# A change to a kernel

A Trainium2 kernel in raw Bass. Each change is traced through the code before it is run; then its result is given, and at the end why.

## The inputs

From the reference program:

~~~python
D_MODEL = 1024
BATCH = 1
SEQ = 512
DEPTH = 2
CHUNK = 64
QBLK = 128
FOX_HEADS = 8
FOX_HEAD_DIM = 64
FOX_WIDTH = FOX_HEADS * FOX_HEAD_DIM
DIFF_HEADS = 4
DIFF_HEAD_DIM = 64
DIFF_V_DIM = 2 * DIFF_HEAD_DIM
DIFF_WIDTH = DIFF_HEADS * DIFF_V_DIM
DIFF_QK_WIDTH = DIFF_HEADS * 2 * DIFF_HEAD_DIM
MIX_WIDTH = FOX_WIDTH + DIFF_WIDTH
IN_COLS = 3 * FOX_WIDTH + FOX_HEADS + 2 * DIFF_QK_WIDTH + DIFF_WIDTH
D_FF = 4 * D_MODEL
N_BUCKETS = 32
MAX_DISTANCE = 128
NORM_EPS = 1e-5
SUBLN_EPS = 1e-5
FORGET_BIAS_INIT = 4.0
kernel_name = "hymba_fox_diffattn_sqrelu_trunk"
_drawn_inputs = setup_inputs
def setup_inputs(seed: int = 0) -> dict:
    key = jax.random.key(seed)
    ks = jax.random.split(key, 16)
    nrm = jax.random.normal
    f32 = jnp.float32
    return {
        "x": nrm(ks[0], (BATCH, SEQ, D_MODEL), f32),
        "w_in": nrm(ks[1], (DEPTH, D_MODEL, IN_COLS), f32) * D_MODEL ** -0.5,
        "b_f": FORGET_BIAS_INIT + 0.1 * nrm(ks[2], (DEPTH, FOX_HEADS), f32),
        "lambda_q1": 0.1 * nrm(ks[3], (DEPTH, DIFF_HEAD_DIM), f32),
        "lambda_k1": 0.1 * nrm(ks[4], (DEPTH, DIFF_HEAD_DIM), f32),
        "lambda_q2": 0.1 * nrm(ks[5], (DEPTH, DIFF_HEAD_DIM), f32),
        "lambda_k2": 0.1 * nrm(ks[6], (DEPTH, DIFF_HEAD_DIM), f32),
        "subln_g": 1.0 + 0.02 * nrm(ks[7], (DEPTH, DIFF_V_DIM), f32),
        "w_out": nrm(ks[8], (DEPTH, MIX_WIDTH, D_MODEL), f32) * MIX_WIDTH ** -0.5,
        "norm_attn_g": 1.0 + 0.02 * nrm(ks[9], (DEPTH, D_MODEL), f32),
        "norm_mlp_g": 1.0 + 0.02 * nrm(ks[10], (DEPTH, D_MODEL), f32),
        "w_mlp_in": nrm(ks[11], (DEPTH, D_MODEL, D_FF), f32) * D_MODEL ** -0.5,
        "w_mlp_out": nrm(ks[12], (DEPTH, D_FF, D_MODEL), f32) * D_FF ** -0.5,
        "rel_bias_table": 0.5 * nrm(ks[13], (N_BUCKETS, DIFF_HEADS), f32),
        "final_norm_g": 1.0 + 0.02 * nrm(ks[14], (D_MODEL,), f32),
    }
def setup_inputs(seed=0):
    import zlib
    import numpy as np
    out = dict(_drawn_inputs(seed))
    spreads = {}
    factors = {'b_f': 57.48, 'subln_g': 4.457, 'final_norm_g': 8.363, 'norm_mlp_g': 4.686}
    for name, (base, spread) in spreads.items():
        noise = np.random.default_rng([zlib.crc32(name.encode()), seed]).standard_normal(out[name].shape)
        drawn = base * np.exp(spread * noise) if base else spread * noise
        out[name] = __import__('jax').numpy.asarray(drawn.astype(out[name].dtype))
    for name, factor in factors.items():
        out[name] = (out[name] * factor).astype(out[name].dtype)
    return out
~~~

## The kernel

This version passes the check below. Parts that the changes do not touch are left out, as marked.

~~~python
import math
from contextlib import ExitStack
import concourse.bass as bass
from concourse import mybir
F32 = mybir.dt.float32
F32R = mybir.dt.float32r
BF16 = mybir.dt.bfloat16
ACT = mybir.ActivationFunctionType
ALU = mybir.AluOpType
P = 128
D = 1024
S = 512
DEPTH = 2
FF = 4 * D
KT = D // P
HK = KT // 2
TT = S // P
HD = 64
FOX_HEADS = 8
DIFF_HEADS = 4
WIDTH = 512
N_BUCKETS = 32
CHUNK = 64
EPS = 1e-5
BIG = 1e30
COLS = 256
PK = 4
RING = 4
BIAS_L = 640
GROUPS = FF // D
GROUP_UNITS = 16
DIFF_V = 8
FOX_IN = 12
OUT_DIFF = 24
OUT_FOX = 32
MLP = 40
UNITS = MLP + GROUPS * GROUP_UNITS
PIECES = 96
GM, GN, SUBG, BF, LINIT, LSUB, LQ, WFF = 0, 8, 16, 17, 18, 19, 20, 20 + 4 * HD
NPAR = WFF + KT * FOX_HEADS
DIFF_STEPS, FOX_STEPS = 16, 32
STEPS = DIFF_STEPS + FOX_STEPS
SUBMAPS = 64
DRAIN = 4
PRS = 4
PRIMED = 4
POOL_PIECES = range(16, 32)
TAKEN = KT
NEWTON_STEPS, GATE_STEPS, LAM_STEPS, SUB_STEPS = 3, 4, 5, 4
def bank_of(u):
    return u % 2 if DIFF_V <= u < OUT_FOX else u % 4
def last_in_bank(u):
    if u < 4 or u >= MLP:
        return u - 4
    return max(i for i in range(u) if bank_of(i) == bank_of(u))
def first_piece(u):
    if u < OUT_DIFF:
        return u // 2 * 2
    if u < MLP:
        return OUT_DIFF + (u - OUT_DIFF) // 2
    return (u - (MLP - 32)) // 2 * 2
def pieces_after(u):
    if u % 2 == 0:
        return []
    n = first_piece(u) + RING
    return [n] if OUT_DIFF <= u < MLP else [n, n + 1]
def splits(layer, n, g=0):
    own = POOL_PIECES.stop - POOL_PIECES.start
    if n in POOL_PIECES:
        return layer * own + n - POOL_PIECES.start + 1
    return layer * (PIECES - own) + GROUP_UNITS * g + n + 1 - (own if n >= POOL_PIECES.stop else 0)
def share(i, turns, chunks):
    return range(i * chunks // turns, (i + 1) * chunks // turns)
def units_ending(i, turns, units, per_unit):
    return [u for n, u in enumerate(units) if (n + 1) * per_unit - 1 in share(i, turns, len(units) * per_unit)]
def is_stacked(u):
    return u < OUT_DIFF and u % FOX_IN < 8
def stack_turn(i, turns, units, per_unit):
    now, before = (units_ending(j, turns, units, per_unit) for j in (i, i - 1))
    return [(u, 2, 4) for u in before if is_stacked(u) and u % FOX_IN >= 4] + [(u, 0, 2) for u in now if is_stacked(u)]
def submaps_of(s):
    if s < DIFF_STEPS:
        return [(2 * s + i, 2 * (s // 4) + i) for i in range(2)]
    return [(SUBMAPS // 2 + s - DIFF_STEPS, (s - DIFF_STEPS) // 4)]
def finished_tile(s):
    if s < DIFF_STEPS + DRAIN:
        return (s - DRAIN) // 4 if s >= DRAIN and (s - DRAIN) % 4 == 3 else None
    return None
def fox_tile(s):
    s -= DIFF_STEPS + DRAIN
    return DIFF_HEADS + s // 8 if s >= 0 and s % 8 == 7 else None
def has_scores(i, diff, lead):
    return i + lead < DIFF_STEPS + 2 if diff else i + lead < FOX_STEPS
def tile_after(s, diff):
    return finished_tile(s) if diff else fox_tile(s)
def turn_order():
    order = []
    for diff, first, count in ((True, 0, DIFF_STEPS), (False, DIFF_STEPS, FOX_STEPS)):
        for s in range(first, first + count + DRAIN):
            if s < first + count:
                order.append(("step", s))
            if tile_after(s, diff) is not None:
                order.append(("tile", tile_after(s, diff)))
    return order
TURNS = turn_order()
TURN_OF = {t: i for i, t in enumerate(TURNS)}
DIFF_TURNS, FOX_TURNS = DIFF_STEPS + DRAIN, FOX_STEPS + DRAIN
def build(nc, x_d, w_d, par_d, g0_d, gf_d, const_d, tab_d, onehot_d, out_d):
    with ExitStack() as ctx:
        cursor = [(nc.sbuf_base + 31) // 32 * 32]
        def sb(name, shape, dt=F32, at=None):
            size = 2 if dt == BF16 else 4
            for n in shape[1:]:
                size *= n
            place[name] = cursor[0] if at is None else at
            t = nc.alloc_sbuf_tensor_at(name, shape, dt, offset=place[name])
            if at is None:
                cursor[0] += (size + 31) // 32 * 32
            return t
        def sem(name):
            return ctx.enter_context(nc.semaphore(name))
# ... lines 122 to 130 left out
        fq = sb("fq", [P, 8, S])
# ... lines 132 to 134 left out
        def tiles_of(*spots):
            return [place[name] + 4 * S * t for name, tiles in spots for t in tiles]
        def act_tiles(*tiles):
            return [(name, [t]) for t in tiles for name in ("act_hi", "act_lo")]
# ... lines 139 to 141 left out
        fox_queries = tiles_of(("fq", range(8)))
# ... lines 143 to 156 left out
        gf = sb("gf", [P, KT])
# ... lines 158 to 175 left out
        bank = [ctx.enter_context(nc.psum_tensor(f"bank{i}", [P, S], F32)) for i in range(8)]
        SB, TB, OB = 2, 4, 6
        slip_scratch = nc.dram_tensor("slip_scratch", (DIFF_HEADS, P * BIAS_L), F32).ap()
        bias_scratch = nc.dram_tensor("bias_scratch", (P, DIFF_HEADS * S), F32).ap()
        decay_scratch = nc.dram_tensor("decay_scratch", (1, FOX_HEADS * S), F32).ap()
# ... lines 181 to 183 left out
        g0_in, gf_in = sem("g0_in"), sem("gf_in")
        x_in = [sem(f"x_in{i}") for i in range(4)]
# ... lines 186 to 193 left out
        w_hi_ready, w_lo_ready = sem("w_hi_ready"), sem("w_lo_ready")
        w_hi_pool, w_lo_pool = sem("w_hi_pool"), sem("w_lo_pool")
        unit_done = sem("unit_done")
        unit_taken = sem("unit_taken")
        t_ready = sem("t_ready")
        hid_hi, hid_sq = sem("hid_hi"), sem("hid_sq")
        x_ready, x_hi, x_sq = sem("x_ready"), sem("x_hi"), sem("x_sq")
        acc_step = sem("acc_step")
        ss_ready = sem("ss_ready")
        ln_ready, rexp_ready = sem("ln_ready"), sem("rexp_ready")
        newton = sem("newton")
        r_ready = sem("r_ready")
# ... lines 206 to 225 left out
        pt_fox, pt_diff = sem("pt_fox"), sem("pt_diff")
        pv_ready = sem("pv_ready")
        o_out = sem("o_out")
        o_sq = sem("o_sq")
        sub_step, sub_ln, sub_exp, sub_ready = sem("sub_step"), sem("sub_ln"), sem("sub_exp"), sem("sub_ready")
        mix_hi, mix_lo = sem("mix_hi"), sem("mix_lo")
        fin_ready = sem("fin_ready")
        block = ctx.enter_context(nc.Block())
        def mix_tile(n):
            return HK + n if n < DIFF_HEADS else n - DIFF_HEADS
        def query_tiles(s, m):
            if s < DIFF_STEPS:
                return *stacked["diff"][m], dv, slice(s // 4 * P, s // 4 * P + P)
            return *stacked["fox"][m], fv, slice(m * HD, m * HD + HD)
        def scratch(u):
            return scr[:, u % 2, :] if u < FOX_IN else fv[:, 2 + u % 2, :]
        def stack_parts(u):
            parts, i = [], u % FOX_IN
            for m in (2 * (i % 4), 2 * (i % 4) + 1):
                q, k_hi, k_lo = stacked["diff" if u < FOX_IN else "fox"][m]
                own, other = (slice(0, HD), slice(HD, P))[::1 if m % 2 == 0 else -1]
                if i < 4:
                    parts.append((own, q[own, :], q[own, :], q[other, :]))
                else:
                    parts += [(own, k_hi[own, :], k_hi[rows, :], k_lo[rows, :]) for rows in (own, other)]
            return parts
        def stack_count(layer, u, n):
            i = u % FOX_IN
            return 48 * layer + u // FOX_IN * 24 + (2 * i if i < 4 else 8 + 4 * (i - 4)) + n
        def wait_split(engine, layer, n, g=0):
            if n in POOL_PIECES:
                engine.wait_ge(w_lo_pool, splits(layer, n))
            else:
                engine.wait_ge(w_lo_ready, splits(layer, n, g) + PRIMED)
        @block.sync
        def _(sp):
            def piece(layer, n, slot):
                sp.dma_start(raw[:, slot, :], w_d[bass.ds(layer * PIECES + n, 1), :, :].rearrange("o p c -> (o p) c")
                             ).then_inc(raw_in[slot], 16)
            def some_pieces(layer, a, b):
                for n in range(a, b):
                    wait_split(sp, layer, n - RING)
                    piece(layer, n, n % RING)
            def rings(layer, a, b):
                with sp.Fori(a // RING, b // RING) as ring:
                    for i in range(RING):
                        sp.wait_ge(w_lo_ready, splits(layer, a) + PRIMED + RING * ring + i - RING - a)
                        piece(layer, RING * ring + i, i)
            def head_bias(h):
                sp.dma_start(bias[:, h % 2, :], bias_scratch[:, h * S:(h + 1) * S]).then_inc(bias_in[h % 2], 16)
            with sp.Fori(0, DEPTH) as layer:
                for n in range(RING):
                    sp.wait_ge(w_lo_ready, splits(layer, n))
                    if n in (1, 2):
                        sp.wait_ge(x_in[2 * n - 1], 16)
                    piece(layer, n, n)
                sp.wait_ge(unit_taken, layer * UNITS + TAKEN)
                sp.dma_start(par[:], par_d[bass.ds(layer, 1), :, :].rearrange("o p c -> (o p) c")).then_inc(par_in, 16)
                rings(layer, RING, 12)
                sp.wait_ge(bias_saved, 16)
                head_bias(0)
                head_bias(1)
                some_pieces(layer, 12, 16)
                sp.wait_ge(decay_ready, layer + 1)
                sp.dma_start(decay_scratch[0].rearrange("(h s) -> h s", h=FOX_HEADS), scr[0:FOX_HEADS, 0, :]
                             ).then_inc(decay_out, 16)
                sp.wait_ge(decay_out, 16 * layer + 16)
                sp.dma_start(scr[:].rearrange("p h s -> p (h s)"), decay_scratch[:, 0:2 * S].broadcast_to((P, 2 * S))
                             ).then_inc(decay_in, 16)
                some_pieces(layer, 16, 20)
                sp.wait_ge(score_out, SUBMAPS * layer + 8)
                head_bias(2)
                some_pieces(layer, 20, 22)
                sp.wait_ge(score_out, SUBMAPS * layer + 16)
                head_bias(3)
                some_pieces(layer, 22, 30)
                sp.wait_ge(unit_done, UNITS * layer + OUT_DIFF)
                for a, b in ((2, 4), (4, FOX_HEADS)):
                    sp.dma_start(decay[:, a - 2:b - 2, :].rearrange("p h s -> p (h s)"),
                                 decay_scratch[:, a * S:b * S].broadcast_to((P, (b - a) * S))
                                 ).then_inc(decay_rest[a // 4], 16)
                some_pieces(layer, 30, 36)
                rings(layer, 36, PIECES)
            for m in range(KT):
                sp.wait_ge(fin_ready, m + 1)
                sp.dma_start(out_d[:, m, :], fq[:, m, :]).then_inc(out_sent, 16)
            sp.wait_ge(out_sent, 16 * KT)
        @block.tensor
        def _(pe):
            def products(out, stationary, moving, first, last):
                (s_hi, s_lo), (m_hi, m_lo) = stationary, moving
                nc.tensor.matmul(out, s_hi, m_hi, start=first, stop=False)
                nc.tensor.matmul(out, s_hi, m_lo, start=False, stop=False)
                return nc.tensor.matmul(out, s_lo, m_hi, start=False, stop=last)
            def weights(su, kk, cols):
                slot = (first_piece(su) + kk // PK) % RING
                return w_hi[:, slot, kk % PK, cols], w_lo[:, slot, kk % PK, cols]
            def wait_bank(layer, u, before):
                pe.wait_ge(unit_taken, layer * UNITS + before + 1 + TAKEN)
            def one_k(layer, g, su, kk, act, kts):
                hi, lo = act
                if su % 2 == 0 and kk % PK == 0:
                    wait_split(pe, layer, first_piece(su) + kk // PK, g)
                cols = slice(su % 2 * P, su % 2 * P + P)
                return products(bank[bank_of(su)][:], weights(su, kk, cols), (hi[:, kts[kk], :], lo[:, kts[kk], :]),
                                kk == 0, kk == len(kts) - 1)
            def unit(layer, g, su, act, kts=range(KT), tile_wait=None):
                wait_bank(layer, su, last_in_bank(su) + GROUP_UNITS * g)
                for kk in range(len(kts)):
                    if tile_wait:
                        tile_wait(kk)
                    last = one_k(layer, g, su, kk, act, kts)
                    if kk == len(kts) - 1:
                        last.then_inc(unit_done, 1)
                    yield
            def side_by_side(layer, g, units, act, kts, tile_wait, before_last=None):
                for su in units:
                    wait_bank(layer, su, last_in_bank(su) + GROUP_UNITS * g)
                    for kk in range(len(kts) - 1):
                        if su == units[0]:
                            tile_wait(kk)
                        one_k(layer, g, su, kk, act, kts)
                if before_last:
                    before_last()
                tile_wait(len(kts) - 1)
                for su in units:
                    one_k(layer, g, su, len(kts) - 1, act, kts).then_inc(unit_done, 1)
            def v_unit(layer, u):
                wait_bank(layer, u, last_in_bank(u))
                for i in range(2):
                    tok = slice((2 * (u % 2) + i) * P, (2 * (u % 2) + i + 1) * P)
                    for kk in range(KT):
                        if u % 2 == 0 and i == 0 and kk % PK == 0:
                            wait_split(pe, layer, first_piece(u) + kk // PK)
                        last = products(bank[bank_of(u)][:, i * COLS:(i + 1) * COLS],
                                        (xg_hi[:, kk, tok], xg_lo[:, kk, tok]), weights(u, kk, slice(0, COLS)),
                                        kk == 0, kk == KT - 1)
                        if i == 1 and kk == KT - 1:
                            last.then_inc(unit_done, 1)
                        if kk % 2:
                            yield
            def whole(chunks):
                for _ in chunks:
                    pass
            def sum_of_squares(n_tiles):
                pe.wait_ge(const_in, 16 * 3)
                pe.wait_ge(x_sq, n_tiles)
                nc.tensor.matmul(bank[OB][:], ones[:], sq[:], start=True, stop=True).then_inc(ss_ready, 1)
# ... lines 374 to 387 left out
            def wait_transpose_bank(layer, t):
                if t >= 2:
                    kind, n = TURNS[t - 2]
                    if kind == "tile":
                        pe.wait_ge(mix_lo, 8 * layer + n + 1)
                    elif n < DIFF_STEPS:
                        pe.wait_ge(pt_diff, DIFF_STEPS * layer + n + 1)
                    else:
                        pe.wait_ge(pt_fox, FOX_STEPS * layer + n - DIFF_STEPS + 1)
            def transpose_probs(layer, s):
                c, t = submaps_of(s)[0][0], TURN_OF["step", s]
                wait_transpose_bank(layer, t)
                if s < DIFF_STEPS:
                    pe.wait_ge(mixed_maps, DIFF_STEPS * layer + s + 1)
                else:
                    pe.wait_ge(exp_ready, SUBMAPS * layer + c + 1)
                for i in range(s % 4 + 1):
                    cols = slice(i * P, (i + 1) * P)
                    last = nc.tensor.transpose(bank[TB + t % 2][:, cols], pr[:, c % PRS, cols], ident[:])
                last.then_inc(turn_ready, 1)
# ... lines 408 to 422 left out
            def transpose_outputs(layer, n):
                t = TURN_OF["tile", n]
                wait_transpose_bank(layer, t)
                if n < DIFF_HEADS:
                    pe.wait_ge(sub_ready, DIFF_HEADS * layer + n + 1)
                else:
                    pe.wait_ge(o_out, STEPS * layer + DIFF_STEPS + 8 * (n - DIFF_HEADS) + 8)
                for i in range(TT):
                    last = nc.tensor.transpose(bank[TB + t % 2][:, i * P:(i + 1) * P], outq[:, n % 2, i, :], ident[:])
                last.then_inc(turn_ready, 1)
# ... lines 433 to 458 left out
            with pe.Fori(0, DEPTH) as layer:
# ... lines 460 to 482 left out
                def fox_in():
                    for u in range(FOX_IN, FOX_IN + 8):
                        yield from unit(layer, 0, u, xg)
                    for u in range(FOX_IN + 8, OUT_DIFF):
                        yield from v_unit(layer, u)
                attention(layer, 0, DIFF_STEPS, 1, fox_in(), 12 * KT)
                def out_diff():
                    for u in range(OUT_DIFF, OUT_FOX):
                        yield from unit(layer, 0, u, act, range(HK, KT), lambda kk: pe.wait_ge(mix_lo, 8 * layer + kk + 1))
# ... lines 492 to 497 left out
                def mlp_group(g, first):
                    side_by_side(layer, g, (MLP, MLP + 1), xg, range(KT),
                                 lambda kk: pe.wait_ge(unit_taken, layer * UNITS + OUT_FOX + kk + 1 + TAKEN),
                                 (lambda: sum_of_squares(16 * layer + 2 * KT)) if first else None)
                    for u in range(MLP + 2, MLP + 8):
                        whole(unit(layer, g, u, xg))
                    side_by_side(layer, g, (MLP + 8, MLP + 9), act, range(KT), lambda kk: pe.wait_ge(
                        unit_taken, layer * UNITS + MLP + GROUP_UNITS * g + kk + 1 + TAKEN))
                    for u in range(MLP + 10, MLP + 16):
                        whole(unit(layer, g, u, act))
# ... lines 508 to 512 left out
        def _(act):
            def piece(layer, n, g=0):
                slot = n % RING
                act.wait_ge(raw_in[slot], 16 * (layer * (PIECES // RING) + g * (GROUP_UNITS // RING) + n // RING + 1))
                nc.scalar.activation(w_hi[:, slot, :, :].rearrange("p k c -> p (k c)"), raw[:, slot, :], ACT.Copy
                                     ).then_inc(w_hi_ready, 1)
            def pieces(layer, u, g=0, last=False):
                todo = [n for n in pieces_after(u) if n not in POOL_PIECES and not (last and n >= 32 + GROUP_UNITS)]
                if todo:
                    act.wait_ge(unit_done, layer * UNITS + GROUP_UNITS * g + u + 1)
                for n in todo:
                    piece(layer, n, g)
            def scaled_x(m, count, gains):
                act.wait_ge(x_ready, count)
                nc.scalar.activation(xg_hi[:, m, :], x[:, m, :], ACT.Copy, scale=par[:, gains + m:gains + m + 1]).then_inc(x_hi, 1)
            def stack_high(layer, u, first, end):
                act.wait_ge(unit_taken, layer * UNITS + u + 1 + TAKEN)
                for own, _, hi, _ in stack_parts(u)[first:end]:
                    nc.scalar.activation(hi, scratch(u)[own, :], ACT.Copy).then_inc(stack_hi, 1)
            def rsqrt_of_sum(n):
                act.wait_ge(ss_ready, n)
                nc.scalar.activation(scr[:, 0, :], bank[OB][:], ACT.Ln, scale=1.0 / D, bias=eps[:]).then_inc(ln_ready, 1)
                act.wait_ge(ln_ready, n)
                nc.scalar.activation(scr[:, 0, :], scr[:, 0, :], ACT.Exp, scale=-0.5).then_inc(rexp_ready, 1)
            def softmax(layer, s):
                for c, _ in submaps_of(s):
                    n = (s % 4 + 1) * P
                    act.wait_ge(score_out, SUBMAPS * layer + c + 1)
                    nc.scalar.activation(pr[:, c % PRS, 0:n], pr[:, c % PRS, 0:n], ACT.Exp, scale=-1.0,
                                         bias=neg_max[:, c % 16:c % 16 + 1], accum_out=sums[:, c % 16:c % 16 + 1]
                                         ).then_inc(exp_ready, 1)
# ... lines 544 to 559 left out
            def mixed_hi(layer, n):
                t = TURN_OF["tile", n]
                act.wait_ge(turn_ready, len(TURNS) * layer + t + 1)
                src, dst = bank[TB + t % 2][:], act_hi[:, mix_tile(n), :]
                if n < DIFF_HEADS:
                    nc.scalar.activation(dst, src, ACT.Copy, scale=subg[:]).then_inc(mix_hi, 1)
                else:
                    nc.scalar.activation(dst, src, ACT.Copy).then_inc(mix_hi, 1)
            def sublayer_rsqrt(layer, n):
                act.wait_ge(sub_step, SUB_STEPS * (DIFF_HEADS * layer + n) + 1)
                nc.scalar.activation(rv[:, 1, :], rv[:, 0, :], ACT.Ln).then_inc(sub_ln, 1)
                act.wait_ge(sub_ln, DIFF_HEADS * layer + n + 1)
                nc.scalar.activation(rv[:, 1, :], rv[:, 1, :], ACT.Exp, scale=-0.5).then_inc(sub_exp, 1)
# ... lines 573 to 598 left out
            for i in range(4):
                act.dma_start(x[:, 2 * i:2 * i + 2, :], x_d[:, 2 * i:2 * i + 2, :]).then_inc(x_in[i], 16)
            act.dma_start(ones[:], const_d[2]).then_inc(const_in, 16)
            act.dma_start(ident[:], const_d[0]).then_inc(const_in, 16)
            act.dma_start(dk[:, 3, 0:P], const_d[1]).then_inc(const_in, 16)
            act.dma_start(gf[:], gf_d).then_inc(gf_in, 16)
            act.wait_ge(g0_in, 16)
            flat = fq[:].rearrange("p a b -> p (a b)")
            for h in range(DIFF_HEADS):
                if h:
                    scaled_x(2 * h - 2, 2 * h - 1, GN)
                    scaled_x(2 * h - 1, 2 * h, GN)
                for i, (a, b) in enumerate(((0, S), (S, BIAS_L))):
                    act.wait_ge(tab_ready, 2 * h + i + 1)
                    nc.scalar.activation(flat[:, h * BIAS_L + a:h * BIAS_L + b], bank[2 * h + i][:, 0:b - a], ACT.Copy,
                                         scale=-1.0).then_inc(tab_used, 1)
            scaled_x(KT - 2, KT - 1, GN)
            act.wait_ge(setup, 1)
            with act.Fori(0, DEPTH) as layer:
                piece(layer, 0)
                piece(layer, 1)
                scaled_x(KT - 1, 16 * layer + KT, GN)
                piece(layer, 2)
                piece(layer, 3)
                rsqrt_of_sum(2 * layer + 1)
                act.wait_ge(par_in, 16 * layer + 16)
                nc.scalar.activation(wff_hi[:], par[:, WFF:NPAR].rearrange("p (k c) -> p k c", c=FOX_HEADS), ACT.Copy
# ... lines 626 to 646 left out
                def mlp_group(g, first, last):
                    for i in range(8):
                        if first and i == 0:
                            rsqrt_of_sum(2 * layer + 2)
                        act.wait_ge(t_ready, 32 * layer + 8 * g + i + 1)
                        nc.scalar.activation(act_hi[:, i, :], scr[:, i % 2, :], ACT.Square).then_inc(hid_hi, 1)
                        pieces(layer, MLP + i, g, last)
                    for i in range(8, 16):
                        if last and i < 15:
                            scaled_x(i - 8, 16 * layer + 2 * KT + i - 8 + 1, GN)
                        pieces(layer, MLP + i, g, last)
                mlp_group(0, True, False)
                with act.Fori(1, GROUPS - 1) as g:
                    mlp_group(g, False, False)
                mlp_group(GROUPS - 1, False, True)
            rsqrt_of_sum(2 * DEPTH + 1)
        @block.vector
        def _(dve):
            V = nc.vector
            def piece(layer, n, g=0):
                slot = n % RING
                dve.wait_ge(w_hi_ready, splits(layer, n, g))
                V.tensor_tensor(w_lo[:, slot, :, :].rearrange("p k c -> p (k c)"), raw[:, slot, :],
                                w_hi[:, slot, :, :].rearrange("p k c -> p (k c)").bitcast(F32), ALU.subtract
                                ).then_inc(w_lo_ready, 1)
            def pieces(layer, u, g=0, last=False):
                for n in pieces_after(u):
                    if n not in POOL_PIECES and not (last and n >= 32 + GROUP_UNITS):
                        piece(layer, n, g)
            def x_low(m, count, gains):
                dve.wait_ge(x_hi, count)
                V.scalar_tensor_tensor(xg_lo[:, m, :], x[:, m, :], par[:, gains + m:gains + m + 1], xg_hi[:, m, :].bitcast(F32),
                                       ALU.mult, ALU.subtract).then_inc(unit_taken, 1)
            def norm_factor(n):
                dve.wait_ge(ss_ready, n)
                dve.wait_ge(rexp_ready, n)
                r0, t = scr[:, 0, :], scr[:, 1, :]
                V.tensor_scalar(t, bank[OB][:], 1.0 / D, EPS, ALU.mult, ALU.add).then_inc(newton, 1)
                dve.wait_ge(newton, NEWTON_STEPS * (n - 1) + 1)
                V.tensor_tensor(t, t, r0, ALU.mult).then_inc(newton, 1)
                dve.wait_ge(newton, NEWTON_STEPS * (n - 1) + 2)
                V.scalar_tensor_tensor(t, t, -0.5, r0, ALU.mult, ALU.mult).then_inc(newton, 1)
                dve.wait_ge(newton, NEWTON_STEPS * n)
                V.scalar_tensor_tensor(r[:], t, 1.5, r0, ALU.add, ALU.mult).then_inc(r_ready, 1)
                dve.wait_ge(r_ready, n)
            def left(layer, u):
                dve.wait_ge(unit_done, layer * UNITS + u + 1)
            def take_input(layer, u):
                left(layer, u)
# ... lines 696 to 700 left out
                else:
# ... lines 702 to 704 left out
                    for half in range(2):
                        tt = 2 * (u % 2) + half
                        last = V.tensor_scalar(v[:, tt, c0:c0 + COLS], ps[:, half * COLS:(half + 1) * COLS],
                                               rcol[:, tt:tt + 1], None, ALU.mult)
                last.then_inc(unit_taken, 1)
            def stack_low(layer, u, first, end):
                parts = stack_parts(u)[first:end]
                dve.wait_ge(stack_hi, stack_count(layer, u, first + len(parts)))
                for own, hi, _, lo in parts:
                    V.tensor_tensor(lo, scratch(u)[own, :], hi.bitcast(F32), ALU.subtract).then_inc(stack_lo, 1)
            def take_output(layer, u):
                left(layer, u)
                m = (u - OUT_DIFF) % 8
                add = V.tensor_tensor(x[:, m, :], bank[bank_of(u)][:], x[:, m, :], ALU.add)
                if u < OUT_FOX:
                    add.then_inc(unit_taken, 1)
                else:
                    add.then_inc(x_ready, 1)
                    x_low(m, 16 * layer + KT + m + 1, GM)
# ... lines 724 to 743 left out
            def reciprocals(layer, s):
                c, n = submaps_of(s)[0][0], len(submaps_of(s))
                dve.wait_ge(exp_ready, SUBMAPS * layer + c + n)
                V.reciprocal(rsum[:, c % 16:c % 16 + n], sums[:, c % 16:c % 16 + n]).then_inc(rsum_ready, 1)
            def combine(layer, s):
                c, n = submaps_of(s)[0][0], (s % 4 + 1) * P
                dve.wait_ge(rsum_ready, STEPS * layer + s + 1)
                V.tensor_scalar(wgt[:, s % 4:s % 4 + 1], sums[:, c % 16:c % 16 + 1], rsum[:, c % 16 + 1:c % 16 + 2], nlam[:],
                                ALU.mult, ALU.mult).then_inc(wgt_ready, 1)
                dve.wait_ge(wgt_ready, DIFF_STEPS * layer + s + 1)
                first, second = pr[:, c % PRS, 0:n], pr[:, c % PRS + 1, 0:n]
                V.scalar_tensor_tensor(first, second, wgt[:, s % 4:s % 4 + 1], first, ALU.mult, ALU.add).then_inc(mixed_maps, 1)
            def mixed_low(layer, n):
                dve.wait_ge(mix_hi, 8 * layer + n + 1)
                src, kt = bank[TB + TURN_OF["tile", n] % 2][:], mix_tile(n)
                hi = act_hi[:, kt, :].bitcast(F32)
                if n < DIFF_HEADS:
                    V.scalar_tensor_tensor(act_lo[:, kt, :], src, subg[:], hi, ALU.mult, ALU.subtract).then_inc(mix_lo, 1)
                else:
                    V.tensor_tensor(act_lo[:, kt, :], src, hi, ALU.subtract).then_inc(mix_lo, 1)
            def sublayer_mean(layer, n):
                dve.wait_ge(o_sq, DIFF_STEPS * layer + 4 * (n + 1))
                V.tensor_scalar(rv[:, 0, :], ssq[:, n % 2, :], 1.0 / P, EPS, ALU.mult, ALU.add).then_inc(sub_step, 1)
            def sublayer_norm(layer, n):
                base = SUB_STEPS * (DIFF_HEADS * layer + n)
                dve.wait_ge(sub_exp, DIFF_HEADS * layer + n + 1)
                V.tensor_tensor(rv[:, 2, :], rv[:, 0, :], rv[:, 1, :], ALU.mult).then_inc(sub_step, 1)
                dve.wait_ge(sub_step, base + 2)
                V.scalar_tensor_tensor(rv[:, 2, :], rv[:, 2, :], -0.5, rv[:, 1, :], ALU.mult, ALU.mult).then_inc(sub_step, 1)
                dve.wait_ge(sub_step, base + 3)
                V.scalar_tensor_tensor(rv[:, 3, :], rv[:, 2, :], 1.5, rv[:, 1, :], ALU.add, ALU.mult).then_inc(sub_step, 1)
                dve.wait_ge(sub_step, base + 4)
                o = outq[:, n % 2, :, :]
                V.tensor_tensor(o, o, rv[:, 3, :].unsqueeze(2).broadcast_to((P, TT, P)), ALU.mult).then_inc(sub_ready, 1)
            def attention(layer, first, count, lead, units, per_unit, take):
                diff, turns = first == 0, count + DRAIN
                for i in range(turns):
# ... lines 781 to 800 left out
                    for u in units_ending(i, turns, units, per_unit):
                        take(layer, u)
                        pieces(layer, u)
            V.memset(eps[:], EPS).then_inc(w_lo_ready, PRIMED)
            V.memset(dk[N_BUCKETS:2 * N_BUCKETS, 0:3, :], 0.0).then_inc(tab_padded, 1)
            V.memset(lam[:], 0.0).then_inc(setup, 1)
            dve.wait_ge(g0_in, 16)
            for i in range(5):
                if i < 4:
                    dve.wait_ge(x_in[i], 16)
                    V.memset(rcol[:, i:i + 1], 0.0).then_inc(x_ready, 2)
                if i > 0:
                    x_low(2 * i - 2, 2 * i - 1, GN)
                if 0 < i < 4:
                    x_low(2 * i - 1, 2 * i, GN)
            with dve.Fori(0, DEPTH) as layer:
                piece(layer, 0)
                piece(layer, 1)
                x_low(KT - 1, 16 * layer + KT, GN)
                piece(layer, 2)
                piece(layer, 3)
                norm_factor(2 * layer + 1)
                dve.wait_ge(wff_hi_ready, layer + 1)
                V.tensor_tensor(wff_lo[:], par[:, WFF:NPAR].rearrange("p (k c) -> p k c", c=FOX_HEADS),
# ... lines 825 to 834 left out
                V.tensor_tensor(nlam[:], lam[:, 2:3], par[:, LINIT:LINIT + 1], ALU.subtract).then_inc(lam_step, 1)
                V.tensor_tensor(subg[:], par[:, SUBG:SUBG + 1], par[:, LSUB:LSUB + 1], ALU.mult).then_inc(lam_step, 1)
                dve.wait_ge(lam_step, LAM_STEPS * (layer + 1))
                for u in range(0, 8, 2):
# ... lines 839 to 871 left out
                def mlp_group(g, first, last):
                    u0 = MLP + GROUP_UNITS * g
                    for i in range(8):
                        if first and i == 0:
                            norm_factor(2 * layer + 2)
                        left(layer, u0 + i)
                        n = 32 * layer + 8 * g + i + 1
                        V.scalar_tensor_tensor(scr[:, i % 2, :], bank[i % 4][:], 0.0, r[:], ALU.max, ALU.mult).then_inc(t_ready, 1)
                        dve.wait_ge(hid_hi, n)
                        dve.wait_ge(hid_sq, n)
                        V.tensor_tensor(act_lo[:, i, :], pt[:, i % 2, :], act_hi[:, i, :].bitcast(F32), ALU.subtract
                                        ).then_inc(unit_taken, 1)
                        pieces(layer, MLP + i, g, last)
                    for i in range(8, 16):
                        m = i - 8
                        left(layer, u0 + i)
                        add = V.tensor_tensor(x[:, m, :], bank[i % 4][:], x[:, m, :], ALU.add)
                        if last:
                            add.then_inc(x_ready, 1)
                            if m < KT - 1:
                                x_low(m, 16 * layer + 2 * KT + m + 1, GN)
                        else:
                            add.then_inc(unit_taken, 1)
                        pieces(layer, MLP + i, g, last)
                mlp_group(0, True, False)
                with dve.Fori(1, GROUPS - 1) as g:
                    mlp_group(g, False, False)
                mlp_group(GROUPS - 1, False, True)
            norm_factor(2 * DEPTH + 1)
            dve.wait_ge(gf_in, 16)
            for m in range(KT):
                V.scalar_tensor_tensor(fq[:, m, :], x[:, m, :], gf[:, m:m + 1], r[:], ALU.mult, ALU.mult).then_inc(fin_ready, 1)
        @block.gpsimd
        def _(pool):
            G = nc.gpsimd
            def square_x(m, norm, first=False):
                count = KT * norm + m + 1
                pool.wait_ge(x_ready, count)
                if m == 0:
                    if not first:
                        pool.wait_ge(ss_ready, norm)
                    G.tensor_tensor(sq, x[:, m, :], x[:, m, :], ALU.mult).then_inc(x_sq, 1)
                else:
                    pool.wait_ge(x_sq, count - 1)
                    G.tensor_tensor(pt[:, 1, :], x[:, m, :], x[:, m, :], ALU.mult).then_inc(acc_step, 1)
                    pool.wait_ge(acc_step, (KT - 1) * norm + m)
                    G.tensor_tensor(sq, sq, pt[:, 1, :], ALU.add).then_inc(x_sq, 1)
            def piece(layer, u, n):
                slot = n % RING
                hi, lo, src = w_hi[:, slot, :, :], w_lo[:, slot, :, :], raw[:, slot, :]
                pool.wait_ge(raw_in[slot], 16 * (layer * (PIECES // RING) + n // RING + 1))
                pool.wait_ge(unit_done, layer * UNITS + u + 1)
                G.tensor_tensor(hi.rearrange("p k c -> p (k c)"), src, ones[:, 0:1].broadcast_to((P, PK * COLS)), ALU.mult
                                ).then_inc(w_hi_pool, 1)
                pool.wait_ge(w_hi_pool, splits(layer, n))
                G.tensor_tensor(lo.rearrange("p k c -> p (k c)"), src, hi.rearrange("p k c -> p (k c)").bitcast(F32),
                                ALU.subtract).then_inc(w_lo_pool, 1)
# ... lines 929 to 942 left out
            pool.dma_start(dv[:], slipped[:, :, P - 1:P - 1 + S]).then_inc(slip_in, 16)
            pool.wait_ge(slip_in, 16)
            pool.wait_ge(x_sq, KT)
            G.memset(dv[0:CHUNK, :, S - CHUNK:S], BIG).then_inc(bias_masked, 1)
            pool.wait_ge(bias_masked, 1)
            pool.dma_start(bias_scratch.rearrange("p (h s) -> p h s", h=DIFF_HEADS), dv[:]).then_inc(bias_saved, 16)
            pool.wait_ge(bias_saved, 16)
            with pool.Fori(0, DEPTH) as layer:
                for u in range(FOX_IN, OUT_FOX):
# ... lines 952 to 956 left out
                def mlp_group(g, last):
                    for i in range(8):
                        pool.wait_ge(t_ready, 32 * layer + 8 * g + i + 1)
                        G.tensor_tensor(pt[:, i % 2, :], scr[:, i % 2, :], scr[:, i % 2, :], ALU.mult).then_inc(hid_sq, 1)
                    if last:
                        for m in range(KT):
                            square_x(m, 2 * layer + 2)
                with pool.Fori(0, GROUPS - 1) as g:
                    mlp_group(g, False)
                mlp_group(GROUPS - 1, True)
def t5_one_hot():
    import numpy as np
    rel = np.arange(-(S - 1), BIAS_L - S + 1)
    half, exact, n = N_BUCKETS // 2, N_BUCKETS // 4, np.abs(rel)
    far = np.log(np.maximum(n, 1).astype(np.float32) / np.float32(exact)) / np.float32(math.log(128 / exact))
    far = np.minimum(exact + (far * np.float32(half - exact)).astype(np.int32), half - 1)
    bucket = np.where(rel > 0, half, 0) + np.where(n < exact, n, far)
    return (bucket[None, :] == np.arange(N_BUCKETS)[:, None]).astype(np.float32)
def kernel(x, w_in, b_f, lambda_q1, lambda_k1, lambda_q2, lambda_k2, subln_g, w_out, norm_attn_g, norm_mlp_g,
# ... lines 976 to 979 left out
    def blocks(w):
        w = np.asarray(w).reshape(-1, PK, P, w.shape[1] // COLS, COLS)
        return w.transpose(3, 0, 2, 1, 4).reshape(-1, P, PK * COLS)
    def rows(g):
        return np.asarray(g).reshape(KT, P).T
    w_in, w_out, w1, w2 = (np.asarray(a) for a in (w_in, w_out, w_mlp_in, w_mlp_out))
    gate0 = 3 * WIDTH
    weights, params = [], []
# ... lines 988 to 998 left out
        par[:, LINIT], par[:, LSUB] = lambda_init, 1.0 - lambda_init
        for i, a in enumerate((lambda_q1, lambda_k1, lambda_q2, lambda_k2)):
            par[:, LQ + i * HD:LQ + (i + 1) * HD] = np.asarray(a[l])
        wff = w_in[l][:, gate0:gate0 + FOX_HEADS].reshape(KT, P, FOX_HEADS)
        par[:, WFF:] = wff.transpose(1, 0, 2).reshape(P, KT * FOX_HEADS)
        params.append(par)
    key, query = np.arange(P)[None, :], np.arange(P)[:, None]
    arrays = {
        "x": np.asarray(x)[0].T.reshape(KT, P, S).transpose(1, 0, 2),
        "weights": np.concatenate(weights),
        "params": np.stack(params),
        "g0": rows(norm_attn_g[0]),
        "gf": rows(final_norm_g),
# ... lines 1012 to 1017 left out
    args = [nc.dram_tensor("in_" + n, a.shape, F32, kind="ExternalInput").ap() for n, a in arrays.items()]
    out = nc.dram_tensor("out_T", (P, KT, S), F32, kind="ExternalOutput").ap()
# ... lines 1020 to 1023 left out
~~~

## The check

Each version is built for the chip and then run in the instruction-level simulator with its race detector on. The run must end, and the outputs must be finite and agree with the reference within bounds. A version can fail by a data race, a semaphore race, a deadlock, NaN or inf, wrong values, a read of memory that it has not written, or a refusal by the build. The simulator fills memory that was never written with NaN and refuses most reads of bytes that still belong to an earlier tile.

## Change 1, to the kernel above

~~~diff
--- before.py
+++ after.py
@@ -26,6 +26,9 @@
 COLS = 256
 PK = 4
 RING = 4
+FIN_DVE = 5
+FIN_ORDER = (0, 5, 1, 2, 6, 3, 4, 7)
+EARLY = 2
 BIAS_L = 640
 GROUPS = FF // D
 GROUP_UNITS = 16
@@ -229,7 +232,8 @@
         o_sq = sem("o_sq")
         sub_step, sub_ln, sub_exp, sub_ready = sem("sub_step"), sem("sub_ln"), sem("sub_exp"), sem("sub_ready")
         mix_hi, mix_lo = sem("mix_hi"), sem("mix_lo")
-        fin_ready = sem("fin_ready")
+        fin_scaled = sem("fin_scaled")
+        fin_ready, fin_rest = sem("fin_ready"), sem("fin_rest")
         block = ctx.enter_context(nc.Block())
         def mix_tile(n):
             return HK + n if n < DIFF_HEADS else n - DIFF_HEADS
@@ -273,11 +277,13 @@
                         piece(layer, RING * ring + i, i)
             def head_bias(h):
                 sp.dma_start(bias[:, h % 2, :], bias_scratch[:, h * S:(h + 1) * S]).then_inc(bias_in[h % 2], 16)
+            piece(0, 0, 0)
+            sp.wait_ge(x_in[1], 16)
+            piece(0, 1, 1)
+            sp.wait_ge(x_in[3], 16)
             with sp.Fori(0, DEPTH) as layer:
-                for n in range(RING):
+                for n in range(EARLY, RING):
                     sp.wait_ge(w_lo_ready, splits(layer, n))
-                    if n in (1, 2):
-                        sp.wait_ge(x_in[2 * n - 1], 16)
                     piece(layer, n, n)
                 sp.wait_ge(unit_taken, layer * UNITS + TAKEN)
                 sp.dma_start(par[:], par_d[bass.ds(layer, 1), :, :].rearrange("o p c -> (o p) c")).then_inc(par_in, 16)
@@ -306,8 +312,15 @@
                                  ).then_inc(decay_rest[a // 4], 16)
                 some_pieces(layer, 30, 36)
                 rings(layer, 36, PIECES)
-            for m in range(KT):
-                sp.wait_ge(fin_ready, m + 1)
+                for n in range(EARLY):
+                    sp.wait_ge(w_lo_ready, splits(layer, PIECES + n) + PRIMED - RING)
+                    piece(layer, PIECES + n, n)
+            for i in range(KT):
+                m = FIN_ORDER[i]
+                if m < FIN_DVE:
+                    sp.wait_ge(fin_ready, m + 1)
+                else:
+                    sp.wait_ge(fin_rest, m - FIN_DVE + 1)
                 sp.dma_start(out_d[:, m, :], fq[:, m, :]).then_inc(out_sent, 16)
             sp.wait_ge(out_sent, 16 * KT)
         @block.tensor
@@ -320,8 +333,12 @@
             def weights(su, kk, cols):
                 slot = (first_piece(su) + kk // PK) % RING
                 return w_hi[:, slot, kk % PK, cols], w_lo[:, slot, kk % PK, cols]
-            def wait_bank(layer, u, before):
-                pe.wait_ge(unit_taken, layer * UNITS + before + 1 + TAKEN)
+            def wait_bank(layer, g, u):
+                before = last_in_bank(u)
+                if OUT_FOX <= before < MLP and (u < MLP or isinstance(g, int)):
+                    pe.wait_ge(x_ready, 16 * layer + KT + before - OUT_FOX + 1)
+                else:
+                    pe.wait_ge(unit_taken, layer * UNITS + before + GROUP_UNITS * g + 1 + TAKEN)
             def one_k(layer, g, su, kk, act, kts):
                 hi, lo = act
                 if su % 2 == 0 and kk % PK == 0:
@@ -330,7 +347,7 @@
                 return products(bank[bank_of(su)][:], weights(su, kk, cols), (hi[:, kts[kk], :], lo[:, kts[kk], :]),
                                 kk == 0, kk == len(kts) - 1)
             def unit(layer, g, su, act, kts=range(KT), tile_wait=None):
-                wait_bank(layer, su, last_in_bank(su) + GROUP_UNITS * g)
+                wait_bank(layer, g, su)
                 for kk in range(len(kts)):
                     if tile_wait:
                         tile_wait(kk)
@@ -340,7 +357,7 @@
                     yield
             def side_by_side(layer, g, units, act, kts, tile_wait, before_last=None):
                 for su in units:
-                    wait_bank(layer, su, last_in_bank(su) + GROUP_UNITS * g)
+                    wait_bank(layer, g, su)
                     for kk in range(len(kts) - 1):
                         if su == units[0]:
                             tile_wait(kk)
@@ -351,7 +368,7 @@
                 for su in units:
                     one_k(layer, g, su, len(kts) - 1, act, kts).then_inc(unit_done, 1)
             def v_unit(layer, u):
-                wait_bank(layer, u, last_in_bank(u))
+                wait_bank(layer, 0, u)
                 for i in range(2):
                     tok = slice((2 * (u % 2) + i) * P, (2 * (u % 2) + i + 1) * P)
                     for kk in range(KT):
@@ -517,7 +534,7 @@
                 nc.scalar.activation(w_hi[:, slot, :, :].rearrange("p k c -> p (k c)"), raw[:, slot, :], ACT.Copy
                                      ).then_inc(w_hi_ready, 1)
             def pieces(layer, u, g=0, last=False):
-                todo = [n for n in pieces_after(u) if n not in POOL_PIECES and not (last and n >= 32 + GROUP_UNITS)]
+                todo = [n for n in pieces_after(u) if n not in POOL_PIECES and not (last and n >= 32 + GROUP_UNITS + EARLY)]
                 if todo:
                     act.wait_ge(unit_done, layer * UNITS + GROUP_UNITS * g + u + 1)
                 for n in todo:
@@ -608,15 +625,16 @@
                 if h:
                     scaled_x(2 * h - 2, 2 * h - 1, GN)
                     scaled_x(2 * h - 1, 2 * h, GN)
+                if h == 2:
+                    piece(0, 0)
                 for i, (a, b) in enumerate(((0, S), (S, BIAS_L))):
                     act.wait_ge(tab_ready, 2 * h + i + 1)
                     nc.scalar.activation(flat[:, h * BIAS_L + a:h * BIAS_L + b], bank[2 * h + i][:, 0:b - a], ACT.Copy,
                                          scale=-1.0).then_inc(tab_used, 1)
+            piece(0, 1)
             scaled_x(KT - 2, KT - 1, GN)
             act.wait_ge(setup, 1)
             with act.Fori(0, DEPTH) as layer:
-                piece(layer, 0)
-                piece(layer, 1)
                 scaled_x(KT - 1, 16 * layer + KT, GN)
                 piece(layer, 2)
                 piece(layer, 3)
@@ -659,6 +677,10 @@
                 with act.Fori(1, GROUPS - 1) as g:
                     mlp_group(g, False, False)
                 mlp_group(GROUPS - 1, False, True)
+            act.wait_ge(gf_in, 16)
+            for m in range(FIN_DVE, KT):
+                act.wait_ge(x_ready, 16 * DEPTH + m + 1)
+                nc.scalar.activation(fq[:, m, :], x[:, m, :], ACT.Copy, scale=gf[:, m:m + 1]).then_inc(fin_scaled, 1)
             rsqrt_of_sum(2 * DEPTH + 1)
         @block.vector
         def _(dve):
@@ -671,7 +693,7 @@
                                 ).then_inc(w_lo_ready, 1)
             def pieces(layer, u, g=0, last=False):
                 for n in pieces_after(u):
-                    if n not in POOL_PIECES and not (last and n >= 32 + GROUP_UNITS):
+                    if n not in POOL_PIECES and not (last and n >= 32 + GROUP_UNITS + EARLY):
                         piece(layer, n, g)
             def x_low(m, count, gains):
                 dve.wait_ge(x_hi, count)
@@ -679,9 +701,9 @@
                                        ALU.mult, ALU.subtract).then_inc(unit_taken, 1)
             def norm_factor(n):
                 dve.wait_ge(ss_ready, n)
-                dve.wait_ge(rexp_ready, n)
                 r0, t = scr[:, 0, :], scr[:, 1, :]
                 V.tensor_scalar(t, bank[OB][:], 1.0 / D, EPS, ALU.mult, ALU.add).then_inc(newton, 1)
+                dve.wait_ge(rexp_ready, n)
                 dve.wait_ge(newton, NEWTON_STEPS * (n - 1) + 1)
                 V.tensor_tensor(t, t, r0, ALU.mult).then_inc(newton, 1)
                 dve.wait_ge(newton, NEWTON_STEPS * (n - 1) + 2)
@@ -813,9 +835,11 @@
                     x_low(2 * i - 2, 2 * i - 1, GN)
                 if 0 < i < 4:
                     x_low(2 * i - 1, 2 * i, GN)
+                if i == 2:
+                    piece(0, 0)
+                if i == 3:
+                    piece(0, 1)
             with dve.Fori(0, DEPTH) as layer:
-                piece(layer, 0)
-                piece(layer, 1)
                 x_low(KT - 1, 16 * layer + KT, GN)
                 piece(layer, 2)
                 piece(layer, 3)
@@ -899,7 +923,7 @@
                 mlp_group(GROUPS - 1, False, True)
             norm_factor(2 * DEPTH + 1)
             dve.wait_ge(gf_in, 16)
-            for m in range(KT):
+            for m in range(FIN_DVE):
                 V.scalar_tensor_tensor(fq[:, m, :], x[:, m, :], gf[:, m:m + 1], r[:], ALU.mult, ALU.mult).then_inc(fin_ready, 1)
         @block.gpsimd
         def _(pool):
@@ -964,6 +988,10 @@
                 with pool.Fori(0, GROUPS - 1) as g:
                     mlp_group(g, False)
                 mlp_group(GROUPS - 1, True)
+            pool.wait_ge(fin_scaled, KT - FIN_DVE)
+            pool.wait_ge(r_ready, 2 * DEPTH + 1)
+            for m in range(FIN_DVE, KT):
+                G.tensor_tensor(fq[:, m, :], fq[:, m, :], r[:], ALU.mult).then_inc(fin_rest, 1)
 def t5_one_hot():
     import numpy as np
     rel = np.arange(-(S - 1), BIAS_L - S + 1)
@@ -1002,6 +1030,7 @@
         wff = w_in[l][:, gate0:gate0 + FOX_HEADS].reshape(KT, P, FOX_HEADS)
         par[:, WFF:] = wff.transpose(1, 0, 2).reshape(P, KT * FOX_HEADS)
         params.append(par)
+    weights.append(np.zeros((EARLY, P, PK * COLS), np.float32))
     key, query = np.arange(P)[None, :], np.arange(P)[:, None]
     arrays = {
         "x": np.asarray(x)[0].T.reshape(KT, P, S).transpose(1, 0, 2),
~~~

### Trace

1. Hunks in order.
   - Constants `FIN_DVE = 5`, `FIN_ORDER`, `EARLY = 2`.
   - Semaphores `fin_scaled`, `fin_rest` are added.
   - SP loads pieces 0 and 1 before the loop, pieces 96 and 97 at the end of each layer, and sends outputs in `FIN_ORDER`.
   - PE `wait_bank` waits on `x_ready` instead of `unit_taken` for banks last used by units 32 to 39.
   - ACT and DVE `pieces` limits rise from 48 to 50, and `piece(0, 0)`, `piece(0, 1)` move into the prologue.
   - ACT scales `fq` tiles 5 to 7 by `gf` at the end; DVE finishes 0 to 4; Pool multiplies 5 to 7 by `r`.
   - DVE `norm_factor` moves `wait_ge(rexp_ready, n)` below the first `tensor_scalar`, which reads `bank[OB]` and writes `scr[:, 1, :]`.
   - The host appends two zero pieces to the weights.

2. Are the end-of-layer loads in bounds and in step? In layer 0 they read rows 96 and 97, the real first pieces of layer 1. In layer 1 they read 192 and 193, which `weights.append(np.zeros((EARLY, P, PK * COLS)...` supplies, assuming the unseen list holds 192 blocks. SP waits for `splits(layer, PIECES + n) + PRIMED - RING`, which is 80·layer + 81 + n. Less the 4 primed, that is 77 + n splits of this layer, and piece 92 + n is the split numbered 92 + n + 1 - 16 = 77 + n. The raw slot is therefore free.

3. Which units convert them? For u = 53, `first_piece` gives 44, so `pieces_after` gives 48, 49; in group 3 these are 96, 97. For u = 55 it gives 50, 51, which the new limit still excludes. ACT waits for `raw_in[0]` at 16·(24·layer + 12 + 12 + 1), the 25th load of that slot, which is SP's piece 96. DVE waits for `w_hi_ready` at 80·layer + 81, the number `splits(layer + 1, 0)` needs. The old contents of slots 0 and 1 are pieces 92 and 93, read by units 52 and 53; ACT waits for `unit_done` through unit 53, and DVE's `left(layer, u0 + i)` covers `w_lo`. Units 54 and 55 read slots 2 and 3. The overwrite is ordered.

4. Can this circle? At i = 13 ACT issues `scaled_x(5, ...)`, then the pieces. DVE adds, does `x_low(5, ...)`, then the pieces. SP needs only splits 92 and 93, made at unit 49. No cycle appears. In layer 1, SP's n = 2 wait of 83 equals 79 real splits, exactly through old piece 94.

5. Prologue order. SP's first load needs nothing, and its second waits for `x_in[1]`, sent by ACT at the start. DVE at i = 2 raises `x_ready` to 6, does `x_low(2)` and `x_low(3)`, then waits for one high half; ACT at h = 2 does `scaled_x(2)`, `scaled_x(3)`, then that piece. At i = 3 DVE finishes `x_low(4)`, `x_low(5)`, then waits for two; ACT gives the second after `tab_ready` 8. The printed DVE code contributes only `tab_padded`, before all this. The PE table code is left out, but no printed line closes a cycle. Whether `w_hi` shares bytes with prologue tables lies in omitted allocation lines and cannot be decided.

6. Is `x_ready` the right replacement in `wait_bank`? Unit 36 uses bank 0 after unit 32; the target is 16·layer + 8 + 1. Eight counts come from the prologue and `take_output` adds one per output of units 32 to 39 after reading the bank, so the count means unit 32's bank is read. Unit 40 waits for 16·layer + 13, unit 36's add. For a symbolic g the old count stays. An integer g of 3 would take the wrong branch; the PE calls are left out, so this stays open. The operand `xg` keeps its own `unit_taken` waits.

7. Final scaling. ACT waits for `x_ready` at 33 + m: 8 + 16 + 8 + m + 1, the last add of tile m. `gf_in` is awaited. Pool waits for all three `fin_scaled` and for `r_ready` 5, reads and writes SBUF only, and raises `fin_rest` in the order 5, 6, 7. SP waits for m - 4, giving 1, 2, 3. `FIN_ORDER` names each tile once. ACT now writes `fq` before the last `ss_ready`; the fox reads of `fq` precede the final adds through PE's in-order matmuls. Any alias of `sq` is not printed.

8. Does the moved `rexp_ready` wait keep the Newton values? The first operation uses only `bank[OB]` and writes `t`, in `scr[:, 1, :]`. ACT writes `scr[:, 0, :]`, and DVE waits for `rexp_ready` before it reads `r0`. The `newton` counts are unchanged. The earlier readers of slot 1 in the MLP were awaited with `hid_hi` and `hid_sq`. Values and SBUF bytes are safe.

9. And the PSUM side of that move? PE ends the sum with `.then_inc(ss_ready, 1)` into `bank[OB]`. ACT then runs `act.wait_ge(ss_ready, n)` and the `ACT.Ln` reading all of `bank[OB][:]`. DVE runs `dve.wait_ge(ss_ready, n)` and `V.tensor_scalar(t, bank[OB][:], ...)`. Before, `rexp_ready` followed the Exp, itself behind `ln_ready`, so the Ln read had ended. Now no semaphore lies between the two reads: same bank, all four quadrants, 512 columns each, released by one increment.

10. Are two reads harmless? The Trainium skill's page "PSUM — Partial Sum Buffer" states that two engines on one bank and quadrant at once raise a collision, ScalarE read with VectorE read included, and that colliding readers mostly get wrong data. The hardware does not arbitrate. For n = 5 ACT first finishes its three scalings, all available before the sum of squares is complete, so both engines can be waiting when `ss_ready` arrives. The same pairing exists for n = 1 to 4. Nothing printed closes it.

11. Weighing. Piece counts, slots, output shares and the `x_ready` waits agree. The unseen aliases and PE group calls are open but unsupported as faults. The one fault the printed lines show is the unordered ACT and DVE access to `bank[OB]`, met first at the first norm. The doubt is whether the detector counts two reads as a conflict; the forecast is a PSUM bank conflict there.

Verdict before the run: it fails with a data race (chance of passing: 38 in 100).

### Result

The version failed with a data race.

~~~text
PsumBankConflict: PSUM bank conflict (core 0): Activation READ(bank6) and the earlier DVE READ(bank6) both use PSUM bank 6, partitions 0-31, and nothing orders them: the earlier instruction is DVE instruction #20 and engine Activation is only synchronized with DVE instructions through #16.
Prior Instruction I-5403 : DVE TensorScalarPtr wait:S[ss_ready]>=R[DVE_tmp_5400] out=[dt.float32@scr_116_set+512:[[1024, 128], [1, 512]]] in=[dt.float32@bank6_set:[[512, 128], [1, 512]], 0.0009765625, 0.00001] op0=AluOpType.mult reverse0=False op1=AluOpType.add reverse1=False apply_transpose=False is_tensor_scalar_addr=False is_scalar_tensor_tensor=False is_tensor_tensor_scan=False negate_second_output=False  update:S[newton]++1
Current Instruction I-4061 : ACT Activation wait:S[ss_ready]>=R[Activation_tmp_4058] out=[dt.float32@scr_116_set:[[1024, 128], [1, 512]]] in=[dt.float32@bank6_set:[[512, 128], [1, 512]], dt.float32@eps_136_set:[[1, 128], [1, 1]], 0.0009765625, 0] func=ActivationFunctionType.Ln  update:S[ln_ready]++1
~~~

## Trying a fix

Steps 9 and 10 found this. ACT's `Ln`, I-4061, and DVE's `tensor_scalar`, I-5403, read bank6, which is `bank[OB]`, behind the same `ss_ready`. DVE must wait for `ln_ready`, count n; restoring `rexp_ready` there would also put the Exp back before the first Newton operation.

~~~diff
--- before.py
+++ after.py
@@ -702,4 +702,5 @@
             def norm_factor(n):
                 dve.wait_ge(ss_ready, n)
+                dve.wait_ge(ln_ready, n)
                 r0, t = scr[:, 0, :], scr[:, 1, :]
                 V.tensor_scalar(t, bank[OB][:], 1.0 / D, EPS, ALU.mult, ALU.add).then_inc(newton, 1)
~~~

`ln_ready` rises once per norm, when the Ln has finished reading the bank, so count n orders DVE's read after it in all five norms. ACT's Ln needs only `ss_ready`, so no circle arises, and its next increment comes later on the same engine. The Exp writes slot 0 while DVE writes slot 1. The run stopped at the first norm, so unseen aliases and the left-out PE group calls could still hide a fault, but the printed counts agree. Chance of passing: 85 in 100.

The patched version passed the check.

The run confirms that the `ln_ready` wait removes the bank conflict and that no second fault shows in the simulator; the patched version was not run on a chip. The patch is a cure. It gives up only the overlap of DVE's first read with the Ln and still leaves that operation free to run beside the Exp. "DVE must wait for `ln_ready`" is too strong: `rexp_ready` above the read would also order the two. The run tested no other hunk alone.

## Why change 1 failed

The deciding rule is in the Trainium skill's PSUM page and in the message: two engines may not be in one bank and quadrant together, reads included. The page measured that pairing raising a collision on 20 of 20 executes, so a chip would be harmed whenever these reads overlap (not run there). In the starting kernel the `rexp_ready` wait stood above DVE's read, and the Exp that raises it follows `act.wait_ge(ln_ready, n)`.

The trace in hindsight. The forecast was right. Step 9 decided it: it saw that only `ss_ready` releases both reads. Step 10 supplied the read-against-read rule. The piece counts recount: 97 - 16 = 81 splits for piece 96, the 25th `raw_in` load, and `x_ready` 33 + m.

The message settles step 11's doubt: two reads do count. Steps 5 to 7 left open the aliases of `w_hi` and `sq` and the PE call with an integer g of 3. The patched version keeps those lines and passed, so the simulator found no fault there; nothing on a chip follows. Step 8 argued slot 1 of `scr` only from the MLP, not for the norm after attention.

To carry over. When a wait is moved below an instruction to start it earlier, check what else that wait ordered: here `rexp_ready` guarded not only `r0` but also kept the ScalarE and VectorE reads of one PSUM bank apart, and on trn2 two such reads collide when they are in the same quadrant of the bank at the same time.
